# A change to a kernel

A Trainium2 kernel in Tile. Each change is traced through the code before it is run; then its result is given, and at the end why.

## The inputs

From the reference program:

~~~python
D_MODEL = 1024
BATCH = 1
SEQ = 1024
DEPTH = 2
A_GROUPS = 8
A_GROUP_DIM = 64
A_CHUNK = 128
B_HEADS = 8
B_HEAD_DIM = 64
B_KV_GROUPS = 2
B_HPG = B_HEADS // B_KV_GROUPS
CMP_BLOCK = 32
CMP_STRIDE = 16
CMP_HIDDEN = 128
SLC_BLOCK = 64
SLC_TOP_N = 16
WINDOW = 512
Q_BLOCK = 128
FORCED_SCORE = 1e4
REL_BUCKETS = 32
REL_MAX_DIST = 2048
CONV_WIDTH = 31
FFN_DIM = 2816
FFN_CONV_WIDTH = 3
LN_EPS = 1e-5
ALPHA = (2 * DEPTH) ** 0.25
BETA = (8 * DEPTH) ** -0.25
N_AB = (DEPTH + 1) // 2
N_C = DEPTH // 2
A_WIDTH = A_GROUPS * A_GROUP_DIM
B_WIDTH = B_HEADS * B_HEAD_DIM
KV_WIDTH = B_KV_GROUPS * B_HEAD_DIM
AB_IN_WIDTH = 2 * A_WIDTH + B_WIDTH + 6 * KV_WIDTH + 3 * B_HEADS
MIX_WIDTH = A_WIDTH + B_WIDTH
kernel_name = 'hybrid_gmlp_nsa_conformer_convffn_deepnorm'
_first_inputs = setup_inputs
_narrow_inputs = setup_inputs
~~~

The reference program's inputs, by name, type and shape:

~~~text
x: float32 [1, 1024, 1024]
rel_table: float32 [32, 8]
ab_w_in: float32 [1, 1024, 2328]
ab_sgu_ln_g: float32 [1, 512]
ab_sgu_ln_b: float32 [1, 512]
ab_sgu_w: float32 [1, 8, 128, 128]
ab_sgu_b: float32 [1, 8, 128]
ab_cmp_pe_k: float32 [1, 32, 64]
ab_cmp_w1_k: float32 [1, 2048, 128]
ab_cmp_w2_k: float32 [1, 128, 64]
ab_cmp_pe_v: float32 [1, 32, 64]
ab_cmp_w1_v: float32 [1, 2048, 128]
ab_cmp_w2_v: float32 [1, 128, 64]
ab_w_out: float32 [1, 1024, 1024]
c_w_in: float32 [1, 1024, 2048]
c_b_in: float32 [1, 2048]
c_dw_w: float32 [1, 31, 1024]
c_dw_b: float32 [1, 1024]
c_norm_g: float32 [1, 1024]
c_norm_b: float32 [1, 1024]
c_w_out: float32 [1, 1024, 1024]
ffn_w_up: float32 [2, 1024, 5632]
ffn_conv_w: float32 [2, 3, 5632]
ffn_conv_b: float32 [2, 5632]
ffn_w_down: float32 [2, 2816, 1024]
ln_mix_g: float32 [2, 1024]
ln_mix_b: float32 [2, 1024]
ln_ffn_g: float32 [2, 1024]
ln_ffn_b: float32 [2, 1024]
~~~

## The kernel

This version passes the check below.

~~~python
import math
from contextlib import ExitStack
import numpy as np
import concourse.bass as bass
import concourse.tile as tile
from concourse import mybir
from concourse._compat import with_exitstack
F32 = mybir.dt.float32
F32R = mybir.dt.float32r
I32 = mybir.dt.int32
AF = mybir.ActivationFunctionType
OP = mybir.AluOpType
PSUM = bass.MemoryType.PSUM
D = 1024
T = 1024
H = 512
ALPHA = (2 * 2) ** 0.25
EPS = 1e-5
NPAIR = 22
KG = [(0, 8), (8, 16), (16, 22)]
FW = 1152
F2W = 256
VEC = {}
_n = 0
for _name, _w in (("cbin", 16), ("dww", 248), ("dwb", 8), ("cng", 8), ("cnb", 8),
                  ("fw0", 132), ("fb0", 44), ("fw1", 132), ("fb1", 44)):
    VEC[_name] = (_n, _w)
    _n += _w
NVEC = _n
@with_exitstack
def trunk_kernel(ctx, tc, xt, wab, wv, w280, wst, sgub, sgulg, sgulb, pe_k, pe_v, w1k, w1v, w2k, w2v,
                 relt, oneh, ident_in, wout, cwin, cwout, wup, wdn, wlast, vecs, flag, lns, xn, out):
    nc = tc.nc
    pool = lambda name, **k: tc.tile_pool(name=name, bufs=1, reuse_waits="tile", **k)
    const = ctx.enter_context(tc.tile_pool(name="const", bufs=1))
    wp = ctx.enter_context(tc.tile_pool(name="wp", bufs=1))
    ap = ctx.enter_context(tc.tile_pool(name="ap", bufs=1))
    es = ExitStack()
    pe_ = ExitStack()
    ps = pe_.enter_context(pool("ps", space=PSUM))
    def A(tag, dtype=F32, shape=(128, 8, 512), name="A"):
        return ap.tile(list(shape), dtype, name=name, tag=tag, bufs=2)
    def W4(dtype, shape=(128, 1024), name="w", tag="wr"):
        return wp.tile(list(shape), dtype, name=name, tag=tag, bufs={"wr": 3, "wh": 3, "wl": 3}[tag])
    def pss(name="s", shape=(128, 512)):
        return ps.tile(list(shape), F32, name=name, tag="s", bufs=4)
    def psb(name="b", shape=(128, 1024)):
        return ps.tile(list(shape), F32, name=name, tag="b", bufs=2)
    def split(hi, lo, src, leng=None):
        nc.scalar.activation(hi, src, AF.Copy)
        (leng or nc.vector).tensor_tensor(lo, src, hi.bitcast(F32), op=OP.subtract)
    def wload(src, n=1024, leng=None):
        raw = W4(F32, name="wraw")
        wh = W4(F32R, name="wh", tag="wh")
        wl = W4(F32R, name="wl", tag="wl")
        nc.sync.dma_start(raw[:, :n], src)
        nc.scalar.activation(wh[:, :n], raw[:, :n], AF.Copy)
        for c0 in range(0, n, 512):
            c = slice(c0, min(n, c0 + 512))
            (leng or nc.gpsimd).tensor_tensor(wl[:, c], raw[:, c], wh[:, c].bitcast(F32), op=OP.subtract)
        return wh, wl
    def mm3(out_, ah, al, bh, bl, first, last):
        nc.tensor.matmul(out_, ah, bl, start=first, stop=False)
        nc.tensor.matmul(out_, al, bh, start=False, stop=False)
        nc.tensor.matmul(out_, ah, bh, start=False, stop=last)
    def mtile(out_, w, xh, xl, kn=8):
        wh, wl = w
        for k in range(kn):
            s = slice(k * 128, (k + 1) * 128)
            mm3(out_, wh[:, s], wl[:, s], xh[:, k, :], xl[:, k, :], k == 0, k == kn - 1)
    XT = {}
    def load_x(h):
        xh, xl = XT[h] = A("xh", F32R, name="XTh"), A("xl", F32R, name="XTl")
        raw = xp.tile([128, 8, 512], F32, name="xraw", bufs=2)
        cuts = (0, 2, 4, 6, 8) if h else (0, 1, 2, 3, 4, 6, 8)
        for k0, k1 in zip(cuts, cuts[1:]):
            k = slice(k0, k1)
            nc.sync.dma_start(raw[:, k, :], xt[h, :, k, :])
            split(xh[:, k, :], xl[:, k, :], raw[:, k, :])
            yield
    def rev(t_, a, n):
        return t_[:, a + n - 1:(a - 1 if a else None):-1]
    def rstd_of(mv, tmp):
        nc.vector.tensor_scalar(tmp[:, 0:1], mv[:, 1:2], EPS, None, op0=OP.add)
        nc.gpsimd.tensor_tensor(tmp[:, 1:2], tmp[:, 0:1], half, op=OP.pow)
        return tmp[:, 1:2]
    half4 = const.tile([128, 4], F32, name="half4")
    nc.gpsimd.memset(half4, -0.5)
    half = half4[:, 0:1]
    uT = A("z", F32, (128, 4, 1024), name="uT")
    def u_tile(m, w, h):
        p = pss("pu")
        mtile(p, w, *XT[h])
        nc.scalar.activation(uT[:, m, h * H:(h + 1) * H], p, AF.Gelu_apprx_tanh)
    xs = ExitStack()
    xp = xs.enter_context(pool("xraw"))
    x0 = load_x(0)
    wu = [(W4(F32, name="wraw"), W4(F32R, name="wh", tag="wh"), W4(F32R, name="wl", tag="wl")) for _ in range(2)]
    for c0 in (0, 512):
        for m in range(2):
            raw, wh, wl = (t_[:, c0:c0 + 512] for t_ in wu[m])
            nc.sync.dma_start(raw, wab[m][:, c0:c0 + 512])
            split(wh, wl, raw, nc.gpsimd if m else None)
            next(x0)
    for h in range(2):
        for _ in x0 if h == 0 else load_x(1):
            pass
        p = [pss("pu") for _ in range(2)]
        for k in range(8):
            s = slice(k * 128, (k + 1) * 128)
            for m in range(2):
                wh, wl = wu[m][1:]
                xh, xl = (t_[:, k, :] for t_ in XT[h])
                nc.tensor.matmul(p[m], wh[:, s], xh, start=k == 0, stop=False)
                nc.tensor.matmul(p[m], wl[:, s], xh, start=False, stop=False)
                nc.tensor.matmul(p[m], wh[:, s], xl, start=False, stop=k == 7)
        for m in range(2):
            nc.scalar.activation(uT[:, m, h * H:(h + 1) * H], p[m], AF.Gelu_apprx_tanh)
    xs.close()
    ident = const.tile([128, 128], F32, name="ident")
    vec = const.tile([128, NVEC], F32, name="vec")
    V = {n: vec[:, o:o + w] for n, (o, w) in VEC.items()}
    flg = const.tile([128, 1], F32, name="flg")
    def col(n, i):
        return V[n][:, i:i + 1]
    fd = tc.dram_tile([8, FW + F2W], F32, name="fd")
    mixd = tc.dram_tile([8, 128, 1024], F32, name="mixd")
    def tables():
        nc.sync.dma_start(ident, ident_in)
        nc.sync.dma_start(vec, vecs)
        nc.sync.dma_start(flg, flag)
        with pool("tab") as tp:
            rt = tp.tile([33, 8], F32, name="rt")
            nc.sync.dma_start(rt, relt)
            oh = tp.tile([33, FW + F2W], F32, name="oh")
            nc.sync.dma_start(oh, oneh)
            for c0 in range(0, FW + F2W, 512):
                c1 = min(c0 + 512, FW + F2W)
                p = pss("ptab")
                nc.tensor.matmul(p[:8, :c1 - c0], rt, oh[:, c0:c1], start=True, stop=True)
                fs = tp.tile([8, 512], F32, name="fs", bufs=2)
                nc.vector.tensor_scalar(fs[:, :c1 - c0], p[:8, :c1 - c0], -1.0, None, op0=OP.mult)
                nc.sync.dma_start(fd[:, c0:c1], fs[:, :c1 - c0])
    with pool("gm") as gp:
        for m in range(2, 4):
            w = wload(wab[m])
            for h in range(2):
                u_tile(m, w, h)
        wvh = gp.tile([128, 8, 512], F32R, name="wvh")
        wvl = gp.tile([128, 8, 512], F32R, name="wvl")
        for c in range(4):
            raw = W4(F32, (128, 2, 512), name="wvraw")
            nc.sync.dma_start(raw, wv[c])
            split(wvh[:, 2 * c:2 * c + 2, :], wvl[:, 2 * c:2 * c + 2, :], raw, nc.gpsimd)
        wsr = W4(F32, (128, 8, 128), name="wsr")
        nc.sync.dma_start(wsr, wst)
        nc.gpsimd.affine_select(wsr, wsr, pattern=[[0, 8], [1, 128]], compare_op=OP.is_ge, fill=0.0, base=0,
                                channel_multiplier=-1)
        wsh = gp.tile([128, 8, 128], F32R, name="wsh")
        wsl = gp.tile([128, 8, 128], F32R, name="wsl")
        split(wsh, wsl, wsr)
        bT_s = gp.tile([128, 4, 128], F32, name="bTs")
        nc.sync.dma_start(bT_s, sgub)
        lg = gp.tile([128, 512], F32, name="lg")
        lb = gp.tile([128, 512], F32, name="lb")
        for t_, s_ in ((lg, sgulg), (lb, sgulb)):
            nc.sync.dma_start(t_, bass.AP(tensor=s_.tensor, offset=s_.offset, ap=[[0, 128], [1, 512]]))
        tables()
        for c in range(8):
            h, tt = divmod(c, 4)
            xh, xl = XT[h]
            ts = slice(tt * 128, (tt + 1) * 128)
            p = pss("pv")
            for k in range(8):
                mm3(p, xh[:, k, ts], xl[:, k, ts], wvh[:, k, :], wvl[:, k, :], k == 0, k == 7)
            vg = gp.tile([128, 512], F32, name="vg", bufs=2)
            nc.scalar.activation(vg, p, AF.Gelu_apprx_tanh)
            st = gp.tile([128, 6], F32, name="vst", bufs=2)
            mv = gp.tile([128, 2], F32, name="vmv", bufs=2)
            tm = gp.tile([128, 2], F32, name="vtm", bufs=2)
            nc.vector.bn_stats(st, vg)
            nc.vector.bn_aggr(mv, st)
            r = rstd_of(mv, tm)
            nc.vector.tensor_scalar(vg, vg, mv[:, 0:1], r, op0=OP.subtract, op1=OP.mult)
            nc.gpsimd.tensor_tensor(vg, vg, lg, op=OP.mult)
            nc.gpsimd.tensor_tensor(vg, vg, lb, op=OP.add)
            vh = gp.tile([128, 512], F32R, name="vh", bufs=2)
            vl = gp.tile([128, 512], F32R, name="vl", bufs=2)
            split(vh, vl, vg)
            pg = psb("pg", (128, 4, 256))
            for pr in range(4):
                s = slice(pr * 128, (pr + 1) * 128)
                mm3(pg[:, pr, :], vh[:, s], vl[:, s], wsh[:, 2 * pr:2 * pr + 2, :], wsl[:, 2 * pr:2 * pr + 2, :],
                    True, True)
            cs = slice(c * 128, (c + 1) * 128)
            at = gp.tile([128, 4, 128], F32, name="at", bufs=1)
            for hf in range(2):
                r_ = slice(hf * 64, hf * 64 + 64)
                nc.vector.tensor_tensor(at[r_], pg[r_, :, hf * 128:(hf + 1) * 128], bT_s[r_], op=OP.add)
            nc.vector.tensor_tensor(at, at, uT[:, :, cs], op=OP.mult)
            nc.sync.dma_start(mixd[:4, :, cs].rearrange("m p t -> p m t"), at)
    kp = es.enter_context(pool("kv"))
    vcc = kp.tile([128, 2, 128], F32R, name="vcc")
    nc.gpsimd.memset(vcc.bitcast(F32)[64:], 0.0)
    gates = kp.tile([128, 8, 24], F32, name="gates")
    KS = {}
    for n in "sw":
        KS[n] = kp.tile([128, 2, 2, 1088 if n == "s" else 1024], F32R, name="K" + n)
    KX = KS["s"]
    KC, KS["s"] = KX[:, :, :, :64], KX[:, :, :, 64:]
    with pool("cmp") as cp:
        K2 = {}
        for m, pe in ((4, pe_k), (5, pe_v)):
            k2 = K2[m] = cp.tile([128, 2, 2, 1074], F32R, name=f"k2{m}")
            nc.gpsimd.memset(k2[:, :, :, 1057:].bitcast(F32), 0.0)
            w = wload(wab[m])
            per = cp.tile([128, 32], F32, name="per")
            nc.sync.dma_start(per, pe)
            for g in range(2):
                split(k2[:, 0, g, 1025:1057], k2[:, 1, g, 1025:1057], per)
            for h in range(2):
                p = pss("pk")
                mtile(p, w, *XT[h])
                c0 = h * H
                a, b = slice(0, 64), slice(64, 128)
                split(k2[a, 0, 0, c0 + 1:c0 + 513], k2[a, 1, 0, c0 + 1:c0 + 513], p[a])
                split(k2[b, 0, 1, c0:c0 + 512], k2[b, 1, 1, c0:c0 + 512], p[b])
                kf = k2.bitcast(F32)
                lo = max(c0, 1)
                nc.sync.dma_start(kf[b, :, 0, lo:c0 + 512], kf[a, :, 0, lo + 1:c0 + 513])
                if h == 1:
                    nc.sync.dma_start(kf[b, :, 0, H:H + 1], kf[a, :, 0, H + 1:H + 2])
                nc.sync.dma_start(kf[a, :, 1, c0 + 1:c0 + 513], kf[b, :, 1, c0:c0 + 512])
        def keys(i, n):
            w = wload(wab[6 + i])
            K = KS[n]
            for h in range(2):
                p = pss("pk")
                mtile(p, w, *XT[h])
                cs = slice(h * H, (h + 1) * H)
                for g in range(2):
                    a = slice(g * 64, g * 64 + 64)
                    b = slice(64 - g * 64, 128 - g * 64)
                    split(K[a, g, 0, cs], K[a, g, 1, cs], p[a])
                    nc.sync.dma_start(K.bitcast(F32)[b, g, :, cs], K.bitcast(F32)[a, g, :, cs])
        w2t = A("z", F32R, (128, 2, 2, 128), name="w2")
        W2 = {}
        for m, w2 in ((4, w2k), (5, w2v)):
            W2[m] = w2h, w2l = w2t[:, m - 4, 0], w2t[:, m - 4, 1]
            raw = W4(F32, (128, 128), name="w2r")
            nc.sync.dma_start(raw, w2)
            split(w2h, w2l, raw)
        keys(0, "s")
        HID = {}
        for m, w1 in ((4, w1k), (5, w1v)):
            k2 = K2[m]
            p = pss("ph")
            for half_ in range(2):
                wh, wl = wload(w1[half_])
                for i in range(8):
                    rp = half_ * 8 + i
                    s = slice(i * 128, (i + 1) * 128)
                    e = 1 + 2 * rp
                    rh = k2[:, 0, :, e:e + 1041:16]
                    rl = k2[:, 1, :, e:e + 1041:16]
                    mm3(p[:, :132], wh[:, s], wl[:, s], rh, rl, rp == 0, rp == 15)
            bias = cp.tile([128, 1], F32, name="cb", bufs=2)
            nc.vector.tensor_copy(bias, p[:, 64:65])
            hid = cp.tile([128, 2, 64], F32, name="hid")
            nc.scalar.activation(hid, p[:, :132].rearrange("p (g c) -> p g c", c=66)[:, :, :64], AF.Gelu_apprx_tanh,
                                 bias=bias)
            hh = cp.tile([128, 2, 64], F32R, name=f"hh{m}")
            hl = cp.tile([128, 2, 64], F32R, name=f"hl{m}")
            split(hh, hl, hid)
            HID[m] = hh, hl
        keys(1, "w")
        for m, w2 in ((4, w2k), (5, w2v)):
            hh, hl = HID[m]
            w2h, w2l = W2[m]
            p = pss("pc")
            if m == 4:
                mm3(p[:, :128], w2h, w2l, hh, hl, True, True)
                pv_ = p[:, :128].rearrange("p (g c) -> p g c", c=64)
                split(KC[:, :, 0, :], KC[:, :, 1, :], pv_)
            else:
                for g in range(2):
                    mm3(p[:64, g * 64:(g + 1) * 64], hh[:, g, :], hl[:, g, :], w2h[:, :64], w2l[:, :64], True, True)
                    split(vcc[:64, g, :64], vcc[:64, g, 64:], p[:64, g * 64:(g + 1) * 64])
    kp = es.enter_context(pool("kv2"))
    VT = kp.tile([128, 8, 2, 2, 128], F32R, name="VT")
    with pool("qk") as qp:
        wsth = qp.tile([128, 8, 280], F32R, name="w280h")
        wstl = qp.tile([128, 8, 280], F32R, name="w280l")
        QS = {}
        for h in range(2):
            QS[h] = A("xh" if h else "z", F32R, name="QS")
            for m in range(4):
                w = wload(wab[8 + m])
                p = pss("pq")
                mtile(p, w, *XT[h])
                ql = qp.tile([128, 512], F32R, name="ql")
                for e in range(2):
                    a = slice(e * 64, e * 64 + 64)
                    q_ = QS[h][a, 2 * m + e, :]
                    nc.scalar.activation(q_, p[a], AF.Copy, scale=-0.125)
                    nc.vector.scalar_tensor_tensor(ql[a], p[a], -0.125, q_.bitcast(F32), op0=OP.mult, op1=OP.subtract)
                for e in range(2):
                    a = slice(e * 64, e * 64 + 64)
                    b = slice(64 - e * 64, 128 - e * 64)
                    nc.sync.dma_start(QS[h].bitcast(F32)[b, 2 * m + e, :], ql.bitcast(F32)[a])
                if h == 0:
                    c = slice(2 * m, 2 * m + 2)
                    raw = W4(F32, (128, 2, 280), name="wraw")
                    nc.sync.dma_start(raw, w280[m])
                    split(wsth[:, c, :], wstl[:, c, :], raw, nc.gpsimd)
            xh, xl = XT[h]
            for tt in range(4):
                c = 4 * h + tt
                ts = slice(tt * 128, (tt + 1) * 128)
                p = pss("pv")
                for k in range(8):
                    mm3(p[:, :280], xh[:, k, ts], xl[:, k, ts], wsth[:, k, :], wstl[:, k, :], k == 0, k == 7)
                pv_ = p[:, :256].rearrange("p (s g d) -> p s g d", s=2, g=2)
                split(VT[:, c, :, :, :64], VT[:, c, :, :, 64:], pv_)
                nc.scalar.activation(gates[:, c, :], p[:, 256:280], AF.Tanh, scale=0.5)
                nc.vector.tensor_scalar(gates[:, c, :], gates[:, c, :], 1.0, 0.5, op0=OP.add, op1=OP.mult)
    Z = {}
    ST = {}
    def product(lhs, src, kn, done, banks=None):
        for dh in range(2):
            p = banks() if banks and dh == 0 else [psn("d", "pd") for _ in range(4)]
            for b in range((kn + 1) // 2):
                nb = min(2, kn - 2 * b)
                wh, wl = wload(src(dh, b)[:, :nb * 512], nb * 512)
                for tt in range(4):
                    ts = slice(tt * 128, (tt + 1) * 128)
                    for i in range(nb):
                        k = 2 * b + i
                        h_, l_ = lhs(k)
                        s = slice(i * 512, (i + 1) * 512)
                        mm3(p[tt], h_[:, ts], l_[:, ts], wh[:, s], wl[:, s], k == 0, k == kn - 1)
                    if 2 * b + 2 >= kn:
                        done(tt, dh, p[tt])
                yield
    def into(h, first, last):
        z = Z[h]
        if last:
            st = ST[h] = (fp if h else const).tile([128, 4, 2, 6], F32, name="st")
        def f(tt, dh, p):
            zs = z[:, tt, dh * 512:(dh + 1) * 512]
            if first:
                nc.vector.scalar_tensor_tensor(zs, zs, ALPHA, p, op0=OP.mult, op1=OP.add)
            else:
                nc.vector.tensor_tensor(zs, zs, p, op=OP.add)
            if last:
                nc.vector.bn_stats(st[:, tt, dh, :], zs)
        return f
    def mixed(h, m_):
        for k in range(8):
            if h:
                raw = tmp("mraw")
                nc.sync.dma_start(raw, mixd[k, :, H:])
            elif k % 2 == 0:
                raws = W4(F32, (128, 2, 512), name="mraw")
                nc.sync.dma_start(raws, mixd[k:k + 2, :, :H].rearrange("m p t -> p m t"))
            split(*m_[k], raw if h else raws[:, k % 2], None if h else nc.gpsimd)
            if k % 2:
                yield
    def out_proj(h, m_, banks=None):
        Z[h] = A("z", F32, (128, 4, 1024), name="Z")
        for tt in range(4):
            nc.sync.dma_start(Z[h][:, tt, :], xn[h, :, tt, :])
        return product(lambda k: m_[k], lambda dh, b: wout[dh * 4 + b], 8, into(h, True, True), banks)
    def go_banks():
        b = [psb("pd", (128, 2, 512)) for _ in range(2)]
        return [b[i // 2][:, i % 2] for i in range(4)]
    def late(qi):
        if qi == 0:
            mh, ml = A("xh", F32R, name="MTh"), A("xl", F32R, name="MTl")
            m0.extend((mh[:, k, :], ml[:, k, :]) for k in range(8))
            LATE.append(mixed(0, m0))
            next(LATE[0])
            next(LATE[0])
        elif qi == 1:
            for _ in LATE[0]:
                pass
        else:
            if len(LATE) == 1:
                LATE.append(out_proj(0, m0, go_banks))
            next(LATE[1])
    m0 = []
    LATE = []
    pe_.close()
    ps = es.enter_context(pool("ps1", space=PSUM))
    with pool("att") as tp:
        units = [(h, m, qi) for h in range(2) for m in range(4) for qi in range(4)]
        TB = {}
        PT = {}
        def tables_of(h, m):
            nb = 512 * (h + 1)
            B = []
            bcm = tp.tile([128, 2, 120], F32, name="bcm", bufs=2)
            nc.gpsimd.memset(bcm[:, :, :57], 1e30)
            for e in range(2):
                hd = 2 * m + e
                b_ = W4(F32, (128, 1152), name="B")
                nc.sync.dma_start(b_[:, 128:128 + nb], bass.AP(tensor=fd.tensor, offset=fd.offset + hd * (FW + F2W),
                                                               ap=[[1, 128], [1, nb]]))
                B.append(b_)
                nc.gpsimd.tensor_copy(bcm[:, e, 57:88], b_[:, 128:609:16])
                if h == 1:
                    nc.gpsimd.tensor_copy(bcm[:, e, 88:120], b_[:, 624:1121:16])
                    nc.sync.dma_start(b_[:, :128], bass.AP(tensor=fd.tensor, offset=fd.offset + hd * (FW + F2W) + FW,
                                                           ap=[[1, 128], [1, 128]]))
            return B, bcm
        def front(u):
            h, m, qi = units[u]
            g = m // 2
            if qi == 0:
                TB[h, m] = tables_of(h, m)
            B, bcm = TB[h, m]
            qb = 4 * h + qi
            n = 128 * (qb + 1)
            nn = min(n, 512)
            k0 = n - nn
            far = qb >= 4
            nw = 640 if far else nn
            slot = (("xh", "xl", "", "z", "xl"), ("xh", "xl", "", "z", "xl", "z"))[h]
            slot = slot[u % len(slot)] if u < 30 else ("", "z")[u - 30]
            if slot:
                P = A(slot, F32, (128, 2, 1792), name="P")
            else:
                P = tp.tile([128, 2, 1792], F32, name="P")
            nc.gpsimd.memset(P[:, :, 1728:], 0.0)
            mx = tp.tile([128, 2, 3], F32, name="mx", bufs=4)
            sm = tp.tile([128, 2, 3], F32, name="sm", bufs=4)
            for e in range(2):
                hd = 2 * m + e
                q_ = QS[h][:, hd, qi * 128:(qi + 1) * 128]
                def ttr(dst, src, tab, mi, init=1e30):
                    nc.vector.tensor_tensor_reduce(dst, src, tab, 1.0, init, op0=OP.add, op1=OP.min,
                                                   accum_out=mx[:, e, mi:mi + 1])
                def logits(o, K, a, b):
                    nc.tensor.matmul(o, q_, K[:, 0, a:b], start=True, stop=False)
                    nc.tensor.matmul(o, q_, K[:, 1, a:b], start=False, stop=True)
                def ex(i, o, ln_, mi):
                    nc.scalar.activation(P[:, e, o:o + ln_], P[:, e, o:o + ln_], AF.Exp, bias=mx[:, e, mi:mi + 1],
                                         scale=-1.0, accum_out=sm[:, e, i:i + 1])
                Ls = psb("Ls")
                s0, n1 = (0, 512) if qb == 7 else (64, n) if qb < 3 else (544 - n // 2, n // 2 - 32)
                if qb == 7:
                    logits(Ls[:, :512], KS["s"][:, g], 0, 512)
                else:
                    logits(Ls[:, s0 - 64:s0 + n1], KX[:, g], 0, 64 + n1)
                if n > n1:
                    logits(Ls[:, s0 + n1:s0 + n], KS["s"][:, g], n1, n)
                ttr(P[:, e, :n], Ls[:, s0:s0 + n], rev(B[e], 128, n), 1)
                ex(1, 0, n, 1)
                Lw = psb("Lw")
                logits(Lw[:, :nn], KS["w"][:, g], k0, k0 + nn)
                if far:
                    logits(Lw[:, 512:640], KS["w"][:, g], k0 - 128, k0)
                Lc = Ls[:, s0 - 64:s0]
                if qb == 7:
                    Lc = Lw[:, 640:704]
                    logits(Lc, KC[:, g], 0, 64)
                ttr(P[:, e, 1024:1024 + nw], Lw[:, :nw], rev(B[e], 128 + nn - nw, nw), 2)
                ttr(P[:, e, 1664:1728], Lc, rev(bcm[:, e, :], 8 * qb, 64), 0)
                ex(2, 1024, nw, 2)
                ex(0, 1664, 64, 0)
            nc.vector.tensor_scalar(sm, sm, 1e-30, None, op0=OP.max)
            nc.vector.reciprocal(sm, sm)
            nc.vector.tensor_tensor(sm, sm, gates[:, qb, 6 * m:6 * m + 6].rearrange("p (e b) -> p e b", e=2),
                                    op=OP.mult)
            if qb == 0:
                nc.vector.tensor_scalar(sm[:, :, 0:1], sm[:, :, 0:1], flg, None, op0=OP.mult)
            for i, o, ln_ in ((1, 0, n), (2, 1024, nw), (0, 1664, 64)):
                for e in range(2):
                    nc.gpsimd.tensor_scalar(P[:, e, o:o + ln_], P[:, e, o:o + ln_], sm[:, e, i:i + 1], 0.0,
                                            op0=OP.mult, op1=OP.add)
            PT[u] = P
        def back(u):
            h, m, qi = units[u]
            g = m // 2
            qb = 4 * h + qi
            k0 = max(0, 128 * (qb + 1) - 512)
            nn = 128 * (qb + 1) - k0
            P = PT.pop(u)
            tiles = [(kt * 128, 128, VT[:, kt, 0, g, :]) for kt in range(qb + 1)]
            tiles += [(1024 + i * 128, 128, VT[:, k0 // 128 + i, 1, g, :]) for i in range(nn // 128)]
            if qb >= 4:
                tiles.append((1536, 128, VT[:, k0 // 128 - 1, 1, g, :]))
            tiles.append((1664, 128, vcc[:, g, :]))
            O = ps.tile([128, 256], F32, name="O", bufs=1)
            for i0 in range(0, len(tiles), 2):
                grp = tiles[i0:i0 + 2]
                pt = ps.tile([128, 2, 256], F32, name="pt", bufs=3)
                for j, (o, kn, _) in enumerate(grp):
                    for e in range(2):
                        nc.tensor.transpose(pt[:, j, e * 128:(e + 1) * 128], P[:, e, o:o + kn], ident)
                pth = W4(F32R, (128, 2, 256), name="pth", tag="wh")
                ptl = W4(F32R, (128, 2, 256), name="ptl", tag="wl")
                ng = len(grp)
                split(pth[:, :ng], ptl[:, :ng], pt[:, :ng])
                for j, (o, kn, v_) in enumerate(grp):
                    f, l = i0 + j == 0, i0 + j == len(tiles) - 1
                    nc.tensor.matmul(O, v_, pth[:, j], start=f, stop=False)
                    nc.tensor.matmul(O, v_, ptl[:, j], start=False, stop=l)
                if u >= 30 and i0 == 6:
                    late(2)
            osb = tp.tile([128, 256], F32, name="osb", bufs=2)
            nc.scalar.activation(osb, O, AF.Copy)
            osw = tp.tile([128, 128], F32, name="osw", bufs=2)
            nc.sync.dma_start(osw[0:64], osb[64:128, 0:128])
            nc.sync.dma_start(osw[64:128], osb[0:64, 128:256])
            qs_ = slice(qb * 128, (qb + 1) * 128)
            nc.gpsimd.tensor_tensor(osw[0:64], osb[0:64, 0:128], osw[0:64], op=OP.add)
            nc.gpsimd.tensor_tensor(osw[64:128], osb[64:128, 128:256], osw[64:128], op=OP.add)
            nc.sync.dma_start(mixd[4 + m, :, qs_], osw)
        ahead = 0
        for u in range(32):
            front(u)
            if u >= 30:
                continue
            if u >= ahead:
                back(u - ahead)
            if u == 28:
                late(0)
        for u in range(30 - ahead, 30):
            back(u)
        late(1)
        for u in range(30, 32):
            back(u)
    es.close()
    fp = ctx.enter_context(pool("ffn"))
    ps = ctx.enter_context(pool("ps2", space=PSUM))
    def tmp(name, w=512, bufs=4):
        return fp.tile([128, w], F32, name=name, tag="t", bufs=bufs)
    def psn(tag, name, shape=(128, 512)):
        return ps.tile(list(shape), F32, name=name, tag=tag, bufs={"u": 2, "d": 4, "c": 2}[tag])
    def rstd4(mv):
        t_ = fp.tile([128, 2, 4], F32, name="r4")
        nc.vector.tensor_scalar(t_[:, 0], mv[:, :, 1], EPS, None, op0=OP.add)
        nc.gpsimd.tensor_tensor(t_[:, 1], t_[:, 0], half4, op=OP.pow)
        return t_[:, 1]
    def affine(i):
        g = [fp.tile([128, 1024], F32, name="gb", tag="nrm", bufs=2) for _ in range(2)]
        for k in range(2):
            s_ = lns[2 * i + k]
            nc.sync.dma_start(g[k], bass.AP(tensor=s_.tensor, offset=s_.offset, ap=[[0, 128], [1, 1024]]))
        return g
    def normed(h, tt, gb, pieces=1):
        mv = fp.tile([128, 2], F32, name="mv", bufs=2)
        nc.vector.bn_aggr(mv, ST[h][:, tt])
        r = rstd_of(mv, fp.tile([128, 3], F32, name="tm", bufs=2))
        w = D // pieces
        for i in range(pieces):
            c = slice(i * w, i * w + w)
            zt = Z[h][:, tt, c]
            nc.vector.scalar_tensor_tensor(zt, zt, mv[:, 0:1], gb[0][:, c], op0=OP.subtract, op1=OP.mult)
            nc.vector.scalar_tensor_tensor(zt, zt, r, gb[1][:, c], op0=OP.mult, op1=OP.add)
            yield zt
    def norm(h, gb):
        xh, xl = XT[h] = A("xh", F32R, name="XTh"), A("xl", F32R, name="XTl")
        mv = fp.tile([128, 4, 2], F32, name="mv4")
        for tt in range(4):
            nc.vector.bn_aggr(mv[:, tt], ST[h][:, tt])
        r = rstd4(mv)
        for tt in range(4):
            ts = slice(tt * 128, (tt + 1) * 128)
            n_ = Z[h][:, tt]
            nc.vector.scalar_tensor_tensor(n_, n_, mv[:, tt, 0:1], gb[0], op0=OP.subtract, op1=OP.mult)
            nc.vector.scalar_tensor_tensor(n_, n_, r[:, tt:tt + 1], gb[1], op0=OP.mult, op1=OP.add)
            for k0 in (0, 4):
                p = psn("c", "pn", (128, 4, 128))
                for k in range(4):
                    nc.tensor.transpose(p[:, k, :], n_[:, (k0 + k) * 128:(k0 + k + 1) * 128], ident)
                split(xh[:, k0:k0 + 4, ts], xl[:, k0:k0 + 4, ts], p)
            yield
    bg = []
    def pump(k):
        for _ in range(min(k, len(bg))):
            bg.pop(0)()
    def go(gen, n=10 ** 6, rate=0):
        for _ in range(n):
            if next(gen, 1):
                break
            pump(rate)
    hal = fp.tile([128, 44, 2], F32, name="halo")
    cor = fp.tile([128, 44, 2], F32, name="cor")
    def ffn(h, l, tail=None):
        xh, xl = XT[h]
        z = Z[h]
        cw = V[f"fw{l}"].rearrange("p (m k) -> p m k", k=3)
        cb = f"fb{l}"
        if h == 1:
            cor2 = tmp("cor2")[:, :44]
            nc.vector.tensor_tensor(cor[:, :, 0], hal[:, :, 1], cw[:, :, 1], op=OP.mult)
            nc.vector.tensor_tensor(cor2, hal[:, :, 0], cw[:, :, 0], op=OP.mult)
            nc.vector.tensor_tensor(cor[:, :, 0], cor[:, :, 0], cor2, op=OP.add)
            nc.vector.tensor_tensor(cor[:, :, 1], hal[:, :, 1], cw[:, :, 0], op=OP.mult)
            for i in range(2):
                nc.vector.tensor_tensor(cor[:, :, i], cor[:, :, i], V[cb], op=OP.add)
        prod = {}
        def up(j):
            acc = []
            for e in range(2):
                mt = 2 * j + e
                w = wload(wup[l, mt])
                p = psn("u", "pu")
                mtile(p, w, xh, xl)
                a = tmp("acc")
                nc.scalar.activation(a[:, 2 * h:], p[:, 2 * h:], AF.Identity, scale=cw[:, mt, 2:3], bias=col(cb, mt))
                for i in range(2 * h):
                    nc.scalar.activation(a[:, i:i + 1], p[:, i:i + 1], AF.Identity, scale=cw[:, mt, 2:3],
                                         bias=cor[:, mt, i:i + 1])
                nc.vector.scalar_tensor_tensor(a[:, 1:], p[:, :511], cw[:, mt, 1:2], a[:, 1:], op0=OP.mult, op1=OP.add)
                nc.vector.scalar_tensor_tensor(a[:, 2:], p[:, :510], cw[:, mt, 0:1], a[:, 2:], op0=OP.mult, op1=OP.add)
                if h == 0:
                    nc.vector.tensor_copy(hal[:, mt, :], p[:, 510:512])
                acc.append(a)
                if e == 0:
                    nc.scalar.activation(a, a, AF.Gelu_apprx_tanh)
                    yield
            nc.gpsimd.tensor_tensor(acc[0], acc[0], acc[1], op=OP.mult)
            hi = fp.tile([128, 512], F32R, name="ph", tag="p", bufs=18)
            lo = fp.tile([128, 512], F32R, name="pl", tag="p", bufs=18)
            split(hi, lo, acc[0], nc.gpsimd)
            prod[j] = (hi, lo)
            yield
        def down_last(tail):
            rh, rl = A("xh", F32R, (128, 4, 1024), name="RH"), A("xl", F32R, (128, 4, 1024), name="RL")
            rz = A("z", F32R, (128, 4, 1024), name="RZ")
            parts = [(rh[:, i], rl[:, i]) if i < 4 else (rz[:, i - 4], rz[:, i - 2]) for i in range(6)]
            for i, (wh, wl) in enumerate(parts):
                raw = W4(F32, name="wraw")
                nc.sync.dma_start(raw[:, :1024], wlast[i])
                split(wh, wl, raw[:, :1024], nc.gpsimd)
                yield
            done = into(h, False, True)
            for tt in range(4):
                ts = slice(tt * 128, (tt + 1) * 128)
                for dh in range(2):
                    s = slice(dh * 512, (dh + 1) * 512)
                    p = psn("d", "pd")
                    for k, (wh, wl) in enumerate(parts):
                        ah, al = prod[16 + k]
                        mm3(p, ah[:, ts], al[:, ts], wh[:, s], wl[:, s], k == 0, k == 5)
                    done(tt, dh, p)
                tail(tt)
                yield
        def down(gi):
            j0, j1 = KG[gi]
            return product(lambda k: prod[j0 + k], lambda dh, b: wdn[l, gi * 8 + dh * 4 + b], j1 - j0,
                           into(h, gi == 0, gi == 2))
        done = 0
        for gi, (j0, j1) in enumerate(KG):
            top = min(j1 + 1, NPAIR)
            if tail and gi == 2:
                last = down_last(tail)
            while done < top:
                for _ in up(done):
                    yield
                    if tail and gi == 2 and done < 20:
                        next(last)
                done += 1
            yield from last if tail and gi == 2 else down(gi)
    tails = fp.tile([128, 8, 30], F32, name="tails")
    for n_ in ("cbin", "cng", "cnb"):
        nc.vector.tensor_scalar(V[n_], V[n_], 0.5, None, op0=OP.mult)
    hb, hng, hnb = V["cbin"], V["cng"], V["cnb"]
    CV = {}
    def conv_in(h):
        xh, xl = XT[h]
        dww = V["dww"].rearrange("p (m k) -> p m k", k=31)
        CV[h] = []
        def taps(ht, j):
            c = []
            def first():
                c.append(psn("c", "cacc"))
                nc.scalar.activation(c[0], ht[:, 30:], AF.Identity, scale=dww[:, j, 30:31], bias=col("dwb", j))
            def tap(k):
                def f():
                    nc.vector.scalar_tensor_tensor(c[0] if k else ht[:, :H], ht[:, k:k + H], dww[:, j, k:k + 1],
                                                   c[0], op0=OP.mult, op1=OP.add)
                return f
            return [first] + [tap(k) for k in range(29, -1, -1)]
        for j in range(8):
            ht = fp.tile([128, 30 + H], F32, name="ht", bufs=8)
            p = psn("u", "pca")
            mtile(p, wload(cwin[2 * j]), xh, xl)
            nc.scalar.activation(ht[:, 30:], p, AF.Identity, scale=0.5, bias=hb[:, 2 * j:2 * j + 1])
            yield
            p = psn("u", "pcg")
            mtile(p, wload(cwin[2 * j + 1]), xh, xl)
            th = tmp("th")
            nc.scalar.activation(th, p, AF.Tanh, scale=0.5, bias=hb[:, 2 * j + 1:2 * j + 2])
            nc.vector.scalar_tensor_tensor(ht[:, 30:], th, 1.0, ht[:, 30:], op0=OP.add, op1=OP.mult)
            if h == 0:
                nc.gpsimd.memset(ht[:, :30], 0.0)
                nc.gpsimd.tensor_copy(tails[:, j, :], ht[:, H:])
            else:
                nc.gpsimd.tensor_copy(ht[:, :30], tails[:, j, :])
            CV[h].append(ht)
            bg.extend(taps(ht, j))
            yield
    SC = {}
    def conv_norm(h):
        cv = CV[h]
        sh, sl = SC[h] = A("xh", F32R, name="Sh"), A("xl", F32R, name="Sl")
        for tt in range(4):
            ts = slice(tt * 128, (tt + 1) * 128)
            st = fp.tile([128, 2, 6], F32, name="cst")
            pz = []
            for i in range(2):
                p = psn("d", "pz")
                pz.append(p)
                for k in range(4):
                    nc.tensor.transpose(p[:, k * 128:(k + 1) * 128], cv[4 * i + k][:, ts], ident)
                nc.vector.bn_stats(st[:, i, :], p)
            mv = fp.tile([128, 2], F32, name="mv", bufs=2)
            nc.vector.bn_aggr(mv, st)
            tm = fp.tile([128, 3], F32, name="tm", bufs=2)
            r = rstd_of(mv, tm)
            nc.vector.scalar_tensor_tensor(tm[:, 2:3], mv[:, 0:1], -1.0, r, op0=OP.mult, op1=OP.mult)
            n_ = fp.tile([128, 1024], F32, name="nrm", tag="nrm", bufs=2)
            for i in range(2):
                nc.scalar.activation(n_[:, i * 512:(i + 1) * 512], pz[i], AF.Identity, scale=r, bias=tm[:, 2:3])
            for k0 in (0, 4):
                p = psn("c", "pn", (128, 4, 128))
                for k in range(4):
                    nc.tensor.transpose(p[:, k, :], n_[:, (k0 + k) * 128:(k0 + k + 1) * 128], ident)
                th = n_[:, k0 * 128:k0 * 128 + 512].rearrange("p (k t) -> p k t", k=4)
                for i in range(4):
                    k = k0 + i
                    nc.scalar.activation(p[:, i, :], p[:, i, :], AF.Identity, scale=hng[:, k:k + 1], bias=hnb[:, k:k + 1])
                nc.scalar.activation(th, p, AF.Tanh)
                nc.vector.scalar_tensor_tensor(th, th, 1.0, p, op0=OP.add, op1=OP.mult)
                split(sh[:, k0:k0 + 4, ts], sl[:, k0:k0 + 4, ts], th, nc.gpsimd)
            yield
    def conv_out(h):
        sh, sl = SC[h]
        return product(lambda k: (sh[:, k, :], sl[:, k, :]), lambda dh, b: cwout[dh * 4 + b], 8, into(h, True, True))
    def final(h, gb):
        def f(tt):
            n = 2 if h else 1
            for i, n_ in enumerate(normed(h, tt, gb, n)):
                w = D // n
                nc.sync.dma_start(out[h * H + tt * 128:h * H + (tt + 1) * 128, i * w:i * w + w], n_)
        return f
    def mix(gen, other, k):
        for i, _ in enumerate(gen):
            go(other, k if isinstance(k, int) else k[i])
    O0 = LATE[1]
    m1 = [[fp.tile([128, 512], F32R, name="mt", tag="p", bufs=18) for _ in range(2)] for k in range(8)]
    for _ in mixed(1, m1):
        go(O0, 1)
    g0 = affine(0)
    go(O0)
    O1 = out_proj(1, m1)
    mix(norm(0, g0), O1, 2)
    go(O1)
    F00 = ffn(0, 0)
    mix(norm(1, g0), F00, 1)
    go(F00, 56)
    F10 = ffn(1, 0)
    go(F10, 2)
    g1 = affine(1)
    go(F00)
    mix(norm(0, g1), F10, 1)
    go(F10, 4)
    go(conv_in(0), rate=4)
    go(F10, 40, rate=5)
    pump(10 ** 6)
    mix(conv_norm(0), F10, [3, 3, 2, 2])
    g2 = affine(2)
    go(conv_out(0))
    mix(norm(0, g2), F10, 1)
    F01 = ffn(0, 1)
    go(F01, 2)
    g1 = affine(1)
    go(F10)
    mix(norm(1, g1), F01, 1)
    go(F01, 4)
    go(conv_in(1), rate=4)
    go(F01, 40, rate=5)
    pump(10 ** 6)
    mix(conv_norm(1), F01, [3, 3, 2, 2])
    g2 = affine(2)
    go(conv_out(1))
    mix(norm(1, g2), F01, 1)
    g3 = affine(3)
    F11 = ffn(1, 1, final(1, g3))
    go(F01)
    for tt in range(4):
        final(0, g3)(tt)
        go(F11, 2)
    go(F11)
def _bucket_rows():
    dist = np.arange(1024)
    me = 16
    nf = np.maximum(dist, me).astype(np.float32)
    large = me + (np.log(nf / np.float32(me)) / np.float32(math.log(2048 / me)) * np.float32(32 - me)).astype(np.int32)
    bucket = np.where(dist < me, dist, np.minimum(large, 31))
    f = np.zeros((33, FW + F2W), np.float32)
    for i in range(FW):
        d_ = i - 127
        f[bucket[d_] if 0 <= d_ < 1024 else 32, i] = 1.0
    for i in range(F2W):
        d_ = 385 + i
        f[bucket[d_] if d_ < 512 else 32, FW + i] = 1.0
    return f
def _layout(inputs):
    g = {k: np.asarray(v) for k, v in inputs.items()}
    c = np.ascontiguousarray
    def mt(w):
        k, n = w.shape
        return c(w.reshape(k // 128, 128, n // 128, 128).transpose(2, 1, 0, 3).reshape(n // 128, 128, k))
    def nt(w):
        k, n = w.shape
        if k % 256:
            w, k = np.concatenate([w, np.zeros((128, n), w.dtype)]), k + 128
        return c(w.reshape(k // 256, 2, 128, n // 512, 512).transpose(3, 0, 2, 1, 4).reshape(-1, 128, 1024))
    def pv(a):
        return a.reshape(-1, 128).T
    a = {}
    x = g["x"][0]
    a["xt"] = c(x.T.reshape(8, 128, 2, 512).transpose(2, 1, 0, 3))
    w = g["ab_w_in"][0]
    cols = np.concatenate([np.arange(0, 512), np.arange(1536, 1664), np.arange(1664, 1792), np.arange(1792, 1920),
                           np.arange(2048, 2176), np.arange(1024, 1536)])
    a["wab"] = mt(w[:, cols])
    a["wv"] = c(w[:, 512:1024].reshape(4, 2, 128, 512).transpose(0, 2, 1, 3))
    n280 = np.concatenate([np.arange(1920, 2048), np.arange(2176, 2304), np.arange(2304, 2328)])
    a["w280"] = c(w[:, n280].reshape(4, 2, 128, 280).transpose(0, 2, 1, 3))
    a["wst"] = c(g["ab_sgu_w"][0].transpose(2, 0, 1))
    sb = g["ab_sgu_b"][0].reshape(4, 2, 1, 128)
    a["sgub"] = c(np.broadcast_to(sb, (4, 2, 64, 128)).transpose(1, 2, 0, 3).reshape(128, 4, 128))
    a["sgulg"] = c(g["ab_sgu_ln_g"][0])
    a["sgulb"] = c(g["ab_sgu_ln_b"][0])
    for n in "kv":
        pe = g[f"ab_cmp_pe_{n}"][0].T
        a[f"pe_{n}"] = c(np.concatenate([pe, np.concatenate([pe[:, 1:], pe[:, 31:]], 1)], 0))
        a[f"w1{n}"] = c(g[f"ab_cmp_w1_{n}"][0].reshape(2, 8, 128, 128).transpose(0, 2, 1, 3).reshape(2, 128, 1024))
        w2 = g[f"ab_cmp_w2_{n}"][0]
        a[f"w2{n}"] = c(np.concatenate([w2, w2], 1))
    rt = g["rel_table"]
    a["relt"] = c(np.concatenate([rt, np.full((1, 8), -1e30, rt.dtype)], 0))
    a["oneh"] = _bucket_rows()
    a["ident_in"] = np.eye(128, dtype=np.float32)
    a["wout"] = nt(g["ab_w_out"][0])
    ci = g["c_w_in"][0]
    inter = np.arange(2048).reshape(2, 8, 128).transpose(1, 0, 2).reshape(-1)
    a["cwin"] = mt(ci[:, inter])
    a["cwout"] = nt(g["c_w_out"][0])
    fi = np.arange(5632).reshape(2, 22, 128).transpose(1, 0, 2).reshape(-1)
    a["wup"] = np.stack([mt(g["ffn_w_up"][l][:, fi]) for l in range(2)])
    dn = np.zeros((2, 24, 128, 1024), np.float32)
    for l in range(2):
        for gi, (j0, j1) in enumerate(KG):
            w = nt(g["ffn_w_down"][l][j0 * 128:j1 * 128])
            n = len(w) // 2
            for dh in range(2):
                dn[l, gi * 8 + dh * 4:gi * 8 + dh * 4 + n] = w[dh * n:dh * n + n]
    a["wdn"] = dn
    a["wlast"] = c(g["ffn_w_down"][1][KG[2][0] * 128:].reshape(6, 128, 1024))
    vec = {"cbin": pv(g["c_b_in"][0][inter]), "dwb": pv(g["c_dw_b"][0]),
           "dww": g["c_dw_w"][0].reshape(31, 8, 128).transpose(2, 1, 0).reshape(128, 248),
           "cng": pv(g["c_norm_g"][0]), "cnb": pv(g["c_norm_b"][0])}
    for l in range(2):
        vec[f"fw{l}"] = g["ffn_conv_w"][l][:, fi].reshape(3, 44, 128).transpose(2, 1, 0).reshape(128, 132)
        vec[f"fb{l}"] = pv(g["ffn_conv_b"][l][fi])
    a["vecs"] = c(np.concatenate([vec[n] for n in VEC], 1))
    a["flag"] = (np.arange(128) >= 31).astype(np.float32).reshape(128, 1)
    a["lns"] = np.stack([g[f"ln_{n}_{p}"][l] for l in range(2) for n in ("mix", "ffn") for p in "gb"])
    a["xn"] = c(x.reshape(2, 4, 128, 1024).transpose(0, 2, 1, 3))
    return a
def kernel(**inputs):
    import concourse.bacc as _bacc
    from concourse.bass_utils import run_bass_kernel_spmd as _run
    nc = _bacc.Bacc("TRN2", target_bir_lowering=False, num_devices=1)
    arrays = _layout(inputs)
    args = {n: nc.dram_tensor(n, a.shape, mybir.dt.from_np(a.dtype), kind="ExternalInput").ap() for n, a in arrays.items()}
    out = nc.dram_tensor("out_0_dram", (T, D), F32, kind="ExternalOutput").ap()
    with tile.TileContext(nc, schedule_with_timeline_sim=True) as tc:
        trunk_kernel(tc, **args, out=out)
    r = _run(nc, [arrays], core_ids=[0])
    return r.results[0]["out_0_dram"].reshape(1, T, D)
~~~

## The check

Each version is built for the chip and then run in the instruction-level simulator with its race detector on. The run must end, and the outputs must be finite and agree with the reference within bounds. A version can fail by a data race, a semaphore race, a deadlock, NaN or inf, wrong values, a read of memory that it has not written, or a refusal by the build. The simulator fills memory that was never written with NaN and refuses most reads of bytes that still belong to an earlier tile. Tile gives a tile its slot at its first write; tiles of one tag take their slots in the order in which the code first writes them, while other ready work may be reordered; a deadlock over slots is found when the kernel is built.

## Change 1, to the kernel above

~~~diff
--- before.py
+++ after.py
@@ -566,6 +566,7 @@
         for tt in range(4):
             nc.vector.bn_aggr(mv[:, tt], ST[h][:, tt])
         r = rstd4(mv)
+        yield
         for tt in range(4):
             ts = slice(tt * 128, (tt + 1) * 128)
             n_ = Z[h][:, tt]
@@ -758,16 +759,16 @@
     g0 = affine(0)
     go(O0)
     O1 = out_proj(1, m1)
-    mix(norm(0, g0), O1, 2)
+    mix(norm(0, g0), O1, [2, 2, 2, 2, 0])
     go(O1)
     F00 = ffn(0, 0)
-    mix(norm(1, g0), F00, 1)
+    mix(norm(1, g0), F00, [1, 1, 1, 1, 0])
     go(F00, 56)
     F10 = ffn(1, 0)
     go(F10, 2)
     g1 = affine(1)
     go(F00)
-    mix(norm(0, g1), F10, 1)
+    mix(norm(0, g1), F10, [1, 1, 1, 1, 0])
     go(F10, 4)
     go(conv_in(0), rate=4)
     go(F10, 40, rate=5)
@@ -775,12 +776,12 @@
     mix(conv_norm(0), F10, [3, 3, 2, 2])
     g2 = affine(2)
     go(conv_out(0))
-    mix(norm(0, g2), F10, 1)
+    mix(norm(0, g2), F10, [1, 1, 1, 1, 0])
     F01 = ffn(0, 1)
     go(F01, 2)
     g1 = affine(1)
     go(F10)
-    mix(norm(1, g1), F01, 1)
+    mix(norm(1, g1), F01, [1, 1, 1, 1, 0])
     go(F01, 4)
     go(conv_in(1), rate=4)
     go(F01, 40, rate=5)
@@ -788,7 +789,7 @@
     mix(conv_norm(1), F01, [3, 3, 2, 2])
     g2 = affine(2)
     go(conv_out(1))
-    mix(norm(1, g2), F01, 1)
+    mix(norm(1, g2), F01, [1, 1, 1, 1, 0])
     g3 = affine(3)
     F11 = ffn(1, 1, final(1, g3))
     go(F01)
~~~

### Trace

1. The diff, in order.
- `norm` gains a bare `yield` after `r = rstd4(mv)`. It touches no buffer. It parks the generator while `mv4`, `r4`, `ST[h]`, `Z[h]`, `gb` and the `xh`/`xl` handles are held.
- `mix(norm(0, g0), O1, 2)` becomes `[2, 2, 2, 2, 0]`.
- `norm(1, g0)` with F00, `norm(0, g1)` with F10, `norm(0, g2)` with F10, `norm(1, g1)` with F01 and `norm(1, g2)` with F01 go from 1 to `[1, 1, 1, 1, 0]`.
- No shape, tag, bank or pool changes.

2. Does any list run short? `mix` does `for i, _ in enumerate(gen): go(other, k if isinstance(k, int) else k[i])`. `norm` now yields once plus once per tt, so five times, i = 0..4. Each list has five entries. Six calls of `norm` exist and the diff edits all six. `conv_norm` has no new yield: four yields against `[3, 3, 2, 2]`. The indices fit, and `go(other, 0)` loops over `range(0)` and does nothing.

3. New order, first pair. Trip i=0: aggregates and `r` of half 0, then O1 steps 1-2. Resuming does tt=0, then O1 steps 3-4; a middle trip does tt=1, then steps 5-6; tt=2, then steps 7-8; tt=3, then zero steps. O1 is `product` with kn=8, so 2 x 4 = 8 yields. All 8 are issued, and `go(O1)` ends the generator. Before, the tiles tt each preceded their two steps; now each follows them.

4. Can O1 now see unnormalized data that it formerly saw normalized? O1 reads `m1` (tag p), `wout`, and updates `z = Z[1]`; `norm(0, g0)` touches `Z[0]` and `XT[0]`. `ST[1]` is taken eagerly in `into(1, True, True)` from `fp`, `ST[0]` from `const`. Disjoint data, so nothing is exchanged.

5. `norm(1, g0)` with F00. F00's body starts at its first `next`, where `xh, xl = XT[h]` takes h=0. `mix` exhausted `norm(0, g0)`, tt=3 included, before this, so `XT[0]` and `Z[0]` were written in full in program order. The new first step runs `up(0)` e=0 before any tile of half 1 is normalized. It reads `XT[0]`, weights, `vec`; it writes `hal`, tag t, PSUM tag u. None is half 1.

6. Does the count before `go(F10, 2)` still cover `hal`? F10's first step reads `hal[:, :, 1]` for all 44 columns. F00's yields: ups 0..8 give 18, down 8, ups 9..16 give 16, down 8, ups 17..21 give 10: 60. Steps issued are 4 from `mix` plus 56, also 60. The trailing 0 keeps the sum at 4; the last up has yielded, so every `hal` column has a writer in front of the read.

7. `norm(0, g1)` with F10. `go(F00)` has finished, so `Z[0]` and `ST[0]` are complete. F10 has taken `XT[1]` and `Z[1]`, and after 2 steps proceeds through ups of half 1. Its captured handles are unaffected when `norm` rebinds `XT[0]`. `cor` was computed in its first step.

8. `norm(0, g2)` with F10. Steps before: 2 + 4 + 4 + 40 + 10 = 60, so F10 now enters `down(2)`, kn=6, six yields. It writes `Z[1]` and, through `into(1, False, True)`, a new `ST[1]`. The norm reads `ST[0]`, and its `bn_aggr` lines are issued before the new yield anyway. Four steps are in `mix`, then `go(F01, 2)`, then `go(F10)` finishes. F01 takes `XT[0]` after the norm is exhausted, including tt=3 which now has no step behind it.

9. `norm(1, g1)` and `norm(1, g2)` with F01. F10 is done before the first, so `Z[1]` is final. F01 works on half 0: after 2 + 4 + 4 + 40 + 10 = 60 steps it too is at `down(2)`, writing `Z[0]`, `ST[0]`. Half 1 data are only the norm's. F11 reads `hal` at its first step after `go(F01)`, so all its writers precede it.

10. Slots of `xh` and `xl`, two each. The new tile's first write moves behind one step of the partner, two in the first pair. Could a partner step write another tile of these tags in the gap, reversing the order? `product`, `up` and the plain `down` allocate only wr/wh/wl, t, p, u, d and st. `down_last` allocates `RH`, `RL`, `RZ`, but only with `tail`, hence only in F11, which is created after the last `norm`. The order within both tags is unchanged. The previous holder is also finished: for `norm(0, g0)` that is `MTh`, last read by `go(O0)`; for `norm(0, g2)` the `SC[0]` tile, last read by `go(conv_out(0))`, while F10 no longer needs `XT[1]` after its ups. No new wait cycle appears.

11. Single-slot `mv4` and `r4`. `r` lives across one more partner step, two in the first pair. Other writers: only `norm` uses these names, and two norms never overlap; `conv_norm` uses `mv` and `tm`. `r4` is written through `nc.gpsimd.tensor_tensor(..., op=OP.pow)` and read on Vector; the tile dependency tracking supplies that wait, wherever the yield falls.

12. `gb`, tag `nrm`, two slots. Does anyone claim `nrm` during a mix? `affine` and `conv_norm` run only outside these mixes. The partners do not touch the tag, so both tables survive to tt=3.

13. PSUM. The norm's `pn` uses tag c, two slots; the partners use u or d, different tiles and so different banks. The other holders of c are `cacc` in the conv taps and the `pn` of `conv_norm`. `pump(10 ** 6)` drains `bg` before each `conv_norm`, and for `norm(0, g1)` and `norm(1, g1)` the list `bg` is still or again empty. `mix` calls `go` with rate 0, so no tap enters. The Trainium skill's PSUM page warns that two engines on one bank and quadrant collide; every reader here shares a tile with its writer and is ordered on it. PE only receives transposes later in its stream; each closed accumulation group stays on its own tile, and groups held open by `down(2)` in tag d share no bank with tag c.

14. Arithmetic. Every sum keeps its operand order: the in-place updates of one `Z[h][:, tt]` stay in sequence, and `done` adds to the other half. Values should be identical.

15. Weighing. The riskiest new access is F10's first read of `hal` after the shifted pair with F00; the trailing 0 holding the total at 4 + 56 = 60 closes it. The next is the delayed first write of `xh`/`xl`, closed by the partners allocating neither tag. No fault was found; the forecast is that the version passes.

Verdict before the run: it passes the check (chance of passing: 96 in 100).

### Result

The version passed the check.

## Why change 1 passed

A near version deadlocked:

~~~text
DeadlockException: Deadlock detected!
Tile pd_12414 (needed by I-12425, InstMatmult from kernel.py::63) is waiting for a slot of tag 'd' of pool 'ps2' (bufs=4); all of that tag's slots are held by pd_12374, pd_12375, pd_12376, pd_12377.
Tile wh_12512 (needed by I-12515, InstActivation from kernel.py::57) is waiting for a slot of tag 'wh' (without tag= or offset=, a tile's tag is its name) of pool 'wp' (bufs=3); all of that tag's slots are held by wh_12419, wh_12450, wh_12481.
Tile gb_13015 (needed by I-13017, InstDMACopy from kernel.py::550) is waiting for a slot of tag 'nrm' of pool 'ffn' (bufs=2); all of that tag's slots are held by gb_12409, gb_12410.
[cut]
~~~

From that version to this one:

~~~diff
--- before.py
+++ after.py
@@ -760,8 +760,8 @@
     go(O0)
     O1 = out_proj(1, m1)
-    mix(norm(0, g0), O1, [1, 2, 2, 2, 1])
+    mix(norm(0, g0), O1, [2, 2, 2, 2, 0])
     go(O1)
     F00 = ffn(0, 0)
-    mix(norm(1, g0), F00, 1)
+    mix(norm(1, g0), F00, [1, 1, 1, 1, 0])
     go(F00, 56)
     F10 = ffn(1, 0)
@@ -769,5 +769,5 @@
     g1 = affine(1)
     go(F00)
-    mix(norm(0, g1), F10, 1)
+    mix(norm(0, g1), F10, [1, 1, 1, 1, 0])
     go(F10, 4)
     go(conv_in(0), rate=4)
@@ -777,10 +777,10 @@
     g2 = affine(2)
     go(conv_out(0))
-    mix(norm(0, g2), F10, 1)
+    mix(norm(0, g2), F10, [1, 1, 1, 1, 0])
     F01 = ffn(0, 1)
     go(F01, 2)
     g1 = affine(1)
     go(F10)
-    mix(norm(1, g1), F01, 1)
+    mix(norm(1, g1), F01, [1, 1, 1, 1, 0])
     go(F01, 4)
     go(conv_in(1), rate=4)
@@ -790,5 +790,5 @@
     g2 = affine(2)
     go(conv_out(1))
-    mix(norm(1, g2), F01, 1)
+    mix(norm(1, g2), F01, [1, 1, 1, 1, 0])
     g3 = affine(3)
     F11 = ffn(1, 1, final(1, g3))
~~~

The place most easily broken is `go(conv_out(0))`. Its `product` takes four `d` banks at once, and `ps2` has four. An open group in `down(2)` holds all four until its last block.

`ffn` yields 18 + 8 + 16 + 8 + 10 = 60 times before `down(2)`, which adds six. Here F10 has 2 + 4 + 4 + 40 + 10 = 60 steps before `conv_out(0)`, so no group is open. The entry `0` in `mix(norm(0, g1), F10, [1, 1, 1, 1, 0])` keeps that count. F01 likewise stands at 60 before `conv_out(1)`.

The near version passes plain 1 to a `norm` that yields five times, so F10 reaches 61: four banks taken and one block issued. The ids fit: pd_12374 to pd_12377 plus one 31-id block lead to gb_12409. Two `gb` tiles, two DMAs and the `st` tile then lead to pd_12414, the first bank of `conv_out(0)`.

F10's remaining blocks would free the banks, but they come later in the code and need `wh` slots behind wh_12512. The three `wh` slots are held for `conv_out(0)` blocks waiting on `d`. The message shows both waits; the rule of first writes in code order per tag closes the cycle. The build found it, so there was no program.

On a chip. No chip run of this version is shown, and a pass in the simulator leaves that open.

The trace in hindsight. The forecast was right. Step 8 came closest: its 60 steps before `conv_out(0)` is correct and is the deciding count. It did not compare that count with the four `d` banks `conv_out` takes; step 13 checked open `d` groups only against tag c. The real risk was therefore left unclosed. Step 15 is false in "the trailing 0 holding the total at 4 + 56 = 60 closes it": without the 0 the total is 5 + 56 = 61, which also issues every `hal` write before F10's first step. The pass settles the `xh`/`xl` slot order in the build. No step rested on left-out lines.

To carry over. When a yield is added to a generator that drives another, recount the driven one's steps up to each later call that takes every slot of a tag. It must not be paused inside an open group holding those slots, such as the four `d` banks here, when the group's remaining blocks need slots of another tag, such as `wh`, behind that call's.
